# A change to a kernel

A Trainium2 kernel in raw Bass. Each change is traced through the code before it is run; then its result is given, and at the end why.

## The inputs

From the reference program:

~~~python
D_MODEL = 1024
BATCH = 1
SEQ = 256
DEPTH = 2
N_MIXERS = 2
N_A = (DEPTH + 1) // 2
N_B = DEPTH // 2
D_FF = 2816
LRU_WIDTH = D_MODEL
LRU_HEADS = 16
LRU_HEAD_DIM = LRU_WIDTH // LRU_HEADS
LRU_C = 8.0
CONV_WIDTH = 4
SG_WIDTH = D_MODEL
SG_HEADS = 8
SG_HEAD_DIM = SG_WIDTH // SG_HEADS
CHUNK = 128
NORM_EPS = 1e-6
N_META = 16
ATT_HEAD_DIM = 64
ATT_HEADS = D_MODEL // ATT_HEAD_DIM
ATT_KV_HEADS = ATT_HEADS // 8
ATT_WIDTH = ATT_HEADS * ATT_HEAD_DIM
ATT_KV_WIDTH = ATT_KV_HEADS * ATT_HEAD_DIM
WINDOW = 128
ATT_BLOCK = 128
ROT_DIM = ATT_HEAD_DIM // 4
ROPE_THETA = 500000.0
M_HEADS = 4
M_V_DIM = D_MODEL // M_HEADS
M_QK_DIM = M_V_DIM // 2
M_WIDTH = M_HEADS * M_V_DIM
M_QK_WIDTH = M_HEADS * M_QK_DIM
CHUNK_2 = 64
CONV_K = 4
MIX_WIDTH = ATT_WIDTH + M_WIDTH
SPLIT_SIZES = (ATT_WIDTH, ATT_KV_WIDTH, ATT_KV_WIDTH, ATT_WIDTH,
               M_QK_WIDTH, M_QK_WIDTH, M_WIDTH, M_HEADS, M_HEADS, M_WIDTH, M_WIDTH)
IN_WIDTH = sum(SPLIT_SIZES)
EPS = 1e-6
def setup_inputs(seed=0):
    out = dict(first_inputs(seed))
    for name, value in second_inputs(seed + 1).items():
        if name != "x":
            out[name + "_2"] = value
    return out
def setup_inputs(seed=0):
    import zlib
    import numpy as np
    out = dict(_drawn_inputs(seed))
    spreads = {}
    factors = {'rec_gate_a_b': 8.0,
     'rec_gate_x_b': 8.0,
     'sg_v_norm': 3.509,
     'norm_g_2': 8.0,
     'attn_q_norm_g_2': 8.0,
     'attn_k_norm_g_2': 8.0,
     'attn_sink_2': 8.0,
     'mlstm_conv_b_2': 46.096,
     'mlstm_b_i_2': 64.0,
     'mlstm_out_norm_g_2': 8.0}
    for name, (base, spread) in spreads.items():
        noise = np.random.default_rng([zlib.crc32(name.encode()), seed]).standard_normal(out[name].shape)
        drawn = base * np.exp(spread * noise) if base else spread * noise
        out[name] = __import__('jax').numpy.asarray(drawn.astype(out[name].dtype))
    for name, factor in factors.items():
        out[name] = (out[name] * factor).astype(out[name].dtype)
    return out
~~~

## The kernel

This version passes the check below. Parts that the changes do not touch are left out, as marked.

~~~python
import numpy as np
import concourse.bass as bass
from concourse import mybir
from contextlib import ExitStack
P = 128
D = 1024
NC8 = D // P
SEQ = 256
META = 16
L = META + SEQ
FF = 2816
NF = FF // P
DEPTH = 2
KU = 4
CU = 256
# ... lines 16 to 20 left out
ATT_H, DH, M_H, QK_D = 16, 64, 4, 128
# ... lines 22 to 24 left out
AW = 3 * P
LT = [(0, 128), (128, 256), (256, 272)]
NT = len(LT)
TAIL = 16
# ... lines 29 to 34 left out
_at = 0
for _n, _w in CONST_W.items():
    CONST_AT[_n] = _at
    _at += _w
CONST_ALL = _at
def constants():
# ... lines 41 to 48 left out
    c["tmask"][:] = NEG * hidden(2 * P + i[:, None] % TAIL, np.arange(L)[None])
    c["mmask"][:] = BIG * (i[None] < i[:, None])
    half = ROT // 2
    for h0 in (0, DH):
# ... lines 53 to 55 left out
    c["swap"][i, (i + DH) % P] = 1
    c["head_mean"][i, i // DH] = 1.0 / DH
# ... lines 58 to 60 left out
    for h0 in (0, DH):
# ... lines 62 to 64 left out
    for k in range(NC8 + 1):
        for e in range(2):
            c["sel"][2 * k + e, k * P + e * DH:k * P + (e + 1) * DH] = 1
    return np.concatenate([c[n] for n in CONST_W], 1)
PAR = {}
for _t, _rows in enumerate([
# ... lines 71 to 79 left out
def plan():
    units, pairs, phases = [], [], {}
    def phase(name, src, layer, rows, cols):
        ub, pb = len(units), len(pairs)
        for c0 in cols:
            ks = []
            k = 0
            while k < rows:
                n = min(KU, rows - k) if rows - k != 6 else 3
                ks.append((k, n))
                k += n
            pairs.append([(len(units) + j, k0, n) for j, (k0, n) in enumerate(ks)])
            units.extend((src, layer, k0, n, c0) for k0, n in ks)
        phases[name] = (ub, pb, len(cols))
# ... lines 94 to 112 left out
UNITS, PAIRS, PHASES = plan()
STREAM = ("kv", "mif", "aq", "mqk", "mv", "mo", "ag", "mg")
STREAM_UNITS = sum(2 * PHASES[n + "0"][2] for n in STREAM)
ITEMS = [(g, hd) for g in range(2) for hd in [None, *range(8 * g, 8 * g + 8)]]
VISITS = {u: [] for u in range(STREAM_UNITS)}
VISITS[4].append(("msq", 0))
for _c in range(8):
    VISITS[6 + 2 * (_c // 2)].append(("msq", _c + 1))
VISITS[13].append(("rs", 0))
# ... lines 122 to 135 stand in the diff
                attn_q_norm_g_2, attn_k_norm_g_2, attn_sink_2, mlstm_conv_w_2, mlstm_conv_b_2, mlstm_b_i_2,
                mlstm_b_f_2, mlstm_out_norm_g_2, w_out_2, out):
    fp32, fp32r = mybir.dt.float32, mybir.dt.float32r
    ALU, ACT = mybir.AluOpType, mybir.ActivationFunctionType
    MUL, ADD, SUB, MAX, MIN = ALU.mult, ALU.add, ALU.subtract, ALU.max, ALU.min
# ... lines 141 to 144 left out
    with ExitStack() as ctx:
        def sb(name, shape, dt=fp32):
            return ctx.enter_context(nc.sbuf_tensor(name, shape, dt))
        def sem(name):
            return ctx.enter_context(nc.semaphore(name))
# ... lines 150 to 159 left out
        ones = sb("ones", [P, P])
# ... lines 161 to 169 left out
        bank = [ctx.enter_context(nc.psum_tensor(f"bank{i}", [P, 512], fp32)) for i in range(8)]
# ... lines 171 to 198 left out
        mvt = region(3, D)
        prob = region(2, AW)
        score = region(2, MW)
        pt = region(2, AW)
        va_t = region(3, P)
# ... lines 204 to 207 left out
        qc = pt[:, :, 0:L]
# ... lines 209 to 213 left out
        den_s = region(8, 4)
# ... lines 215 to 217 left out
        n_sq = pt[:, :, 0:L]
        gate_x, gate_t = prob[:, :, 0:L], region(2)
# ... lines 220 to 226 left out
        w_loaded = [sem(f"w_loaded{i}") for i in range(RING)]
        hi_made = sem("hi_made")
        lo_made = sem("lo_made")
        unit_done = sem("unit_done")
        first_done = sem("first_done")
        tile_read = sem("tile_read")
        act_hi = sem("act_hi")
        act_ready = sem("act_ready")
        act_new = sem("act_new")
        silu_done = sem("silu_done")
        gate_scaled = sem("gate_scaled")
        par_loaded, con_loaded, x_loaded, blk_loaded, sg_loaded = (
            sem(n) for n in ("par_loaded", "con_loaded", "x_loaded", "blk_loaded", "sg_loaded"))
        ones_set, zero_set = sem("ones_set"), sem("zero_set")
        par_t, par_ready = sem("par_t"), sem("par_ready")
        xt_done, xt_read = sem("xt_done"), sem("xt_read")
        sq_done, sum_done, rms_done, rstd_ready = (sem(n) for n in ("sq_done", "sum_done", "rms_done", "rstd_ready"))
        pool_ch = sem("pool_ch")
        dch = sem("dch")
        ach = sem("ach")
        final_new, fin_sq = sem("final_new"), sem("fin_sq")
        conv_new, gates_mm, gates_sig, ax_new, mult2, mult_new, rec_gelu, rec_bx = (
            sem(n) for n in ("conv_new", "gates_mm", "gates_sig", "ax_new", "mult2", "mult_new", "rec_gelu", "rec_bx"))
        decay_e = sem("decay_e")
        decay_v = sem("decay_v")
        sg_gelu, sg_sum, sg_rms, ws_tr, vt_tr, vt_read, sg_mm, sg_read, ws_read, sg_rs, sg_sqs = (
            sem(n) for n in ("sg_gelu", "sg_sum", "sg_rms", "ws_tr", "vt_tr", "vt_read", "sg_mm", "sg_read", "ws_read",
                             "sg_rs", "sg_sqs"))
        qsq_new, msq_mm, rs_new, rt_mm, rt_read, rot_mm, qc_new, q_ready = (
            sem(n) for n in ("qsq_new", "msq_mm", "rs_new", "rt_mm", "rt_read", "rot_mm", "qc_new", "q_ready"))
        cos_ready, kx_mm, kx_read, k_swapped = sem("cos_ready"), sem("kx_mm"), sem("kx_read"), sem("k_swapped")
        tail_new = sem("tail_new")
        s_mm, s_max, s_exp, s_rec, s_prob, s_tr, s_pt, s_pv, s_out = (
            sem(n) for n in ("s_mm", "s_max", "s_exp", "s_rec", "s_prob", "s_tr", "s_pt", "s_pv", "s_out"))
# ... lines 261 to 266 stand in the diff
        gate_act = sem("gate_act")
        ot_tr, ot_read, stored = sem("ot_tr"), sem("ot_read"), sem("stored")
        block = ctx.enter_context(nc.Block())
        NORMS = ["in01", "rec_b", "in02", "in11", "sg_b", "in12", "final", "kv0", "kv1"]
        def xview(t, k, n):
# ... lines 272 to 282 left out
        def _(sp):
# ... lines 284 to 298 left out
            for n, src in (("attn_q_norm_g_2", attn_q_norm_g_2), ("attn_k_norm_g_2", attn_k_norm_g_2)):
                t, r, k = PAR[n]
                for e in range(2):
                    sp.dma_start(par_rows[r:r + k, t, e * DH:(e + 1) * DH], src).then_inc(par_loaded, 16)
            def load(U, src, wait):
                n = UNITS[U][3]
                if wait is not None:
# ... lines 306 to 322 left out
            def gate_up(name):
                ub, pb, _ = PHASES[name]
                src, l, _, _, _ = UNITS[ub]
                cols = dram[src][l].rearrange("(s k p) (f j n) -> s f j p k n", k=KU, p=P, f=2, n=CU)
                first = 1 if ub == 0 else 0
                def turn(i):
                    for j in range(4):
                        U = ub + j
                        wait = U - RING + 1 + 4 * i
                        load(U, cols[j % 2, j // 2, i], None if isinstance(i, int) and wait <= 0 else wait)
# ... lines 333 to 338 left out
            for dst, src in ((blocks_a, rec_gate_a_w), (blocks_x, rec_gate_x_w)):
                for e in range(2):
                    sp.dma_start(dst[e * DH:(e + 1) * DH, :, e * DH:(e + 1) * DH],
# ... lines 342 to 345 left out
            for l in range(DEPTH):
                heads = attn_sink_2[l].rearrange("(g c e) -> g e c", g=2, e=2)
                for g in range(2):
                    for e in range(2):
                        src = heads[g, e].rearrange("(c o) -> c o", o=1).broadcast_to((4, TAIL))
                        dst = sink_tail[e * DH:(e + 1) * DH, 2 * l + g:2 * l + g + 1]
                        for c in range(4):
                            sp.dma_start(dst[c * TAIL:(c + 1) * TAIL, :], src[c:c + 1, :].rearrange("c t -> t c")).then_inc(sg_loaded, 16)
            sp.dma_start(sinks[:, :], attn_sink_2.rearrange("(o l) h -> o (l h)", o=1).broadcast_to((P, DEPTH * ATT_H))).then_inc(sg_loaded, 16)
            for g, src in enumerate((mlstm_b_i_2, mlstm_b_f_2)):
# ... lines 356 to 382 left out
        def _(pe):
            mm = nc.tensor.matmul
            def unit(U, k0, n, pair, npair_off, xs, N, first, last, ready, off, tiles=2, wide_x=False):
# ... lines 386 to 388 left out
                for m in range(tiles):
# ... lines 390 to 393 left out
                    for j in range(n):
                        k = k0 + j
                        if m == 0 and ready is not None:
# ... lines 397 to 402 left out
                        mm(acc, wh, xh, start=first and j == 0, stop=False)
                        mm(acc, wh, xl, start=False, stop=False)
                        i_ = mm(acc, wl, xh, start=False, stop=last and j == n - 1)
# ... lines 406 to 411 left out
            def pair(pr, xs, N, ready=None, after=None, tiles=2, wide_x=False):
                us = units_of(pr)
                for j, (U, k0, n) in enumerate(us):
                    unit(U, k0, n, pr, 0, xs, N, j == 0, j == len(us) - 1, ready, 0, tiles, wide_x)
                    if after is not None:
                        after(j)
            xs, ys = (x_hi, x_lo), (y_hi, y_lo)
            def norm_sum(n, T0):
                pe.wait_ge(sq_done, n + 1)
                mm(bank[4][:, T0:L], ones[:, :], sumsq[:, T0:L], start=True, stop=True).then_inc(sum_done, 1)
            def in_phase(name, n, ready):
# ... lines 423 to 426 left out
                with pe.Fori(1, FF // CU) as i:
                    off_half[0] = 4 * i
                    for p in range(2):
                        us = units_of(pb + p)
                        for j, (U, k0, nk) in enumerate(us):
# ... lines 432 to 463 left out
            for c in range(NC8):
# ... lines 465 to 467 left out
                mm(bank[4 + c % 4][:, 0:SEQ], blocks_a[:, c, :], rec_x[:, c, :], start=True, stop=True)
                mm(bank[4 + c % 4][:, SEQ:2 * SEQ], blocks_x[:, c, :], rec_x[:, c, :], start=True,
# ... lines 470 to 490 left out
            for t in range(2):
                i_ = mm(bank[4][:, t:t + 1], sumsq[:, META + t * P:META + (t + 1) * P], ones[:, 0:1], start=True, stop=True)
# ... lines 493 to 503 left out
            for c in range(NC8):
# ... lines 505 to 508 left out
                for t in range(2):
                    i_ = mm(bank[4 + c % 4][:, t * P:(t + 1) * P], v_tok[:, t, c * P:(c + 1) * P], ws_t[:, c, :],
# ... lines 511 to 519 left out
            for l in range(DEPTH):
                I0 = len(ITEMS) * l
                def msq(c):
                    n = 9 * l + c
                    if c == 0:
                        pe.wait_ge(rms_done, 8 + l)
                        if l:
                            pe.wait_ge(m_hm, M_H * l)
                    pe.wait_ge(qsq_new, n + 1)
                    for t, (a, b) in enumerate(LT):
                        at = NR * t + 2 * c
                        i_ = mm(bank[4][0:b - a, at:at + 2], qsq[:, n % 2, a:b], cst("head_mean"), start=True, stop=True)
                    i_.then_inc(msq_mm, 1)
                def rt():
                    pe.wait_ge(rs_new, l + 1)
                    for t, (a, b) in enumerate(LT):
                        i_ = tr(bank[5][0:NR, a:b], norms[0:b - a, 3, NR * t:NR * (t + 1)], ident[0:b - a, 0:b - a])
                    i_.then_inc(rt_mm, 1)
                def rot(c):
# ... lines 539 to 549 left out
                    mm(x1[:, 0:L], rot_g[:, 0 if c else 1, :], src, start=True, stop=True)
                    at = CONST_AT["sel"] + c * P
                    mm(x2[:, 0:L], con[0:NR, at:at + P], r_t[0:NR, :], start=True, stop=True).then_inc(rot_mm, 1)
                def kx():
                    pe.wait_ge(q_ready, 9 * l + 2)
                    mm(bank[4][:, 0:L], cst("swap"), k_att, start=True, stop=True)
                    for t, (a, b) in enumerate(LT):
                        tr(bank[5][0:b - a, t * P:(t + 1) * P], v_att[:, a:b], ident)
                    pe.wait_ge(g_exp, l + 1)
                    for t, (a, b) in enumerate(LT):
                        for w, r in enumerate((3, 5)):
                            at = 3 * P + 8 * t + 4 * w
# ... lines 562 to 589 stand in the diff
                        if v == 0:
                            pe.wait_ge(q_ready, 9 * (l + 1))
                        else:
                            pe.wait_ge(s_max, n)
                        if hd is None:
                            pe.wait_ge(tail_new, 2 * l + g + 1)
                            rows = slice(g * DH, (g + 1) * DH)
                            i_ = mm(bank[4][:, 0:L], q_tail[rows, g, :], k_att[rows, :], start=True, stop=True)
                        else:
                            e = hd % 2
                            rows = slice(e * DH, (e + 1) * DH)
                            kk = k_att if g == e else k_swap
                            qh = q[rows, hd // 2, :]
# ... lines 603 to 614 stand in the diff
                                i_ = tr(bank[5][0:TAIL, 2 * P:3 * P], p[:, 2 * P:2 * P + TAIL], ident)
                            else:
                                i_ = tr(bank[5][:, j * P:(j + 1) * P], p[:, j * P:(j + 1) * P], ident)
                        i_.then_inc(s_tr, 1)
                def mvt_chunk(c):
# ... lines 620 to 623 left out
                    for t, (a, b) in enumerate(LT):
                        i_ = tr(bank[6][0:b - a, t * P:(t + 1) * P], mv[:, c, a:b], ident)
                    i_.then_inc(mt_tr, 1)
                def ml(hd, stage):
                    n = M_H * l + hd
                    if stage == 0:
                        if hd == 0:
                            pe.wait_ge(qk_new, NC8 * (l + 1))
# ... lines 632 to 639 stand in the diff
                            i_ = mm(bank[5][0:b - a, MOFF[t]:MOFF[t] + L - a], qk[:, 4 + hd, a:b], qk[:, hd, a:L],
                                    start=True, stop=True)
                        i_.then_inc(m_qk, 1)
                    if stage == 1:
                        pe.wait_ge(m_pt_new, n + 1)
                        if hd == 0:
                            pe.wait_ge(mt_read, NC8 * (l + 1))
                            pe.wait_ge(s_out, 10 * (l + 1))
                        else:
                            pe.wait_ge(m_hm, n)
                        for w in range(2):
                            for t, (a, b) in enumerate(LT):
                                at = (2 * hd + w) * P
                                mm(bank[6 + w][:, a:L], mvt[0:b - a, t, at:at + P], m_pt[0:b - a, MOFF[t]:MOFF[t] + L - a],
                                   start=t == 0, stop=t == 2)
                        for j, (ja, jb) in enumerate(LT):
                            for t, (a, b) in enumerate(LT[:j + 1]):
                                at = MOFF[t] + ja - a
                                i_ = mm(bank[4][0:jb - ja, 400 + j:401 + j], m_pt[0:b - a, at:at + jb - ja],
                                        ones[0:b - a, 0:1], start=t == 0, stop=t == j)
# ... lines 660 to 672 stand in the diff
                do = dict(msq=msq, rs=lambda n: None, rt=lambda n: rt(), rot=rot, kx=lambda n: kx(), att=att,
                          silu=lambda n: None, mvt=mvt_chunk, ml=lambda hs: ml(*hs))
                u = [0]
                def visits(j):
                    if l == 0 and u[0] == 1:
                        for c in range(NC8):
                            pe.wait_ge(fin_sq, c + 1)
                            i_ = mm(bank[4][:, 0:L], ones[:, :], mv[:, c, :], start=c == 0, stop=c == NC8 - 1)
# ... lines 681 to 683 left out
                    for kind, n in VISITS[u[0]]:
                        do[kind](n)
# ... lines 686 to 705 left out
        def _(act):
# ... lines 707 to 716 left out
            def split_x(dst, k, N, src, scale=None):
                if scale is None:
                    i_ = nc.scalar.copy(xview(dst, k, N), src)
                else:
                    i_ = activation(xview(dst, k, N), src, ACT.Copy, scale=scale)
# ... lines 722 to 728 left out
            def gate_turn(pb, ub, i, first=None):
# ... lines 730 to 732 left out
                if first is not None:
# ... lines 734 to 739 left out
                for m in range(2):
                    act.wait_ge(tile_read, 2 * pb + 2 + m + 1 + o4)
                    if isinstance(i, int):
                        dst = xview(y_hi, 2 * i + m, SEQ)
                    else:
                        dst = y_hi[:, bass.ds(i * (2 * SEQ) + m * SEQ, SEQ)]
                        act.wait_ge(tile_read, 1)
                    nc.scalar.copy(dst, ffn_h[:, m, :]).then_inc(act_hi, 1)
# ... lines 748 to 752 left out
            def out_phase(name, g, N=SEQ, T0=META, before=None):
                ub, pb, npairs = PHASES[name]
                for p in range(npairs):
                    for U, _, _ in units_of(pb + p):
                        split_w(U + LEAD)
                        if before is not None:
                            before()
                            before = None
                    for m in range(2):
                        c = 2 * p + m
                        act.wait_ge(tile_read, 2 * (pb + p) + m + 1)
                        if g is not None:
# ... lines 765 to 848 left out
            for l in range(DEPTH):
                I0 = len(ITEMS) * l
# ... lines 851 to 857 left out
                def att(v):
                    if v < len(ITEMS):
                        g, hd = ITEMS[v]
                        n = I0 + v
# ... lines 862 to 865 left out
                        s, pr = score[:, i, :], prob[:, i, :]
                        nm, den, es = att_s[:, 3 * i + 1, :], att_s[:, 3 * i + 2, :], att_s[:, 6 + i, :]
                        sink = sink_tail[:, 2 * l + g:2 * l + g + 1] if hd is None else sinks[:, l * ATT_H + hd:l * ATT_H + hd + 1]
                        activation(es[:, 0:2], nm[:, 0:2], ACT.Exp, bias=sink)
                        if hd is None:
                            i_ = activation(pr[:, 0:L], s[:, 0:L], ACT.Exp, bias=nm[:, 0:1], accum_out=den[:, 0:1])
                        else:
# ... lines 873 to 893 stand in the diff
                    act.wait_ge(mt_tr, NC8 * l + c + 1)
                    nc.scalar.copy(mvt[:, 0:2, c * P:(c + 1) * P], bank[6][:, 0:2 * P].rearrange("p (t n) -> p t n", n=P))
                    nc.scalar.copy(mvt[0:TAIL, 2, c * P:(c + 1) * P], bank[6][0:TAIL, 2 * P:3 * P]).then_inc(mt_read, 1)
                def ml(hd, stage):
                    n = M_H * l + hd
                    if stage == 0:
                        act.wait_ge(m_bc, n + 1)
                        if n:
                            act.wait_ge(m_pt_new, n)
                        def e(t, x0, x1, src):
                            a, b = LT[t]
                            return activation(m_arg[0:b - a, MOFF[t] + x0 - a:MOFF[t] + x1 - a], src, ACT.Exp, scale=-1.0,
                                              bias=g_tok[0:b - a, t, hd:hd + 1])
                        act.wait_ge(m_arg_new, n + 1)
                        e(0, P, L, bank[4][:, P:L])
                        e(1, 2 * P, L, bank[4][:, 2 * P:L])
                        for t, (a, b) in enumerate(LT):
                            i_ = e(t, a, b, m_arg[0:b - a, MOFF[t]:MOFF[t] + b - a])
                        i_.then_inc(m_exp_new, 1)
                    if stage == 1:
                        act.wait_ge(m_num, n + 1)
                        for w in range(2):
                            i_ = activation(n_sq[:, w, :], bank[6 + w][:, 0:L], ACT.Square)
                        i_.then_inc(m_sq, 1)
                    if stage == 3:
                        act.wait_ge(m_bb, n + 1)
                        if n:
                            act.wait_ge(m_hm, n)
                        nc.scalar.copy(s_b, bank[5][:, 0:L]).then_inc(m_sb, 1)
# ... lines 923 to 929 stand in the diff
                        k = c if ph == "ag" else NC8 + c
                        act.wait_ge(act_new, 16 + 16 * l + k + 1)
                        src = q if ph == "ag" else mv
                        i_ = nc.scalar.copy(y_hi[:, k * L + T0:(k + 1) * L], src[:, c, T0:L])
                        i_.then_inc(act_hi, 1)
                u = 0
                later = None
                for ph in STREAM:
                    pb = PHASES[f"{ph}{l}"][1]
                    for p in range(PHASES[f"{ph}{l}"][2]):
                        for j, (U, _, _) in enumerate(units_of(pb + p)):
                            split_w(U + LEAD)
                            if later:
                                gate_chunks(*later)
                                later = None
                            if u == 1 and l == 0 or u == 0 and l == 1:
                                root(7 + l, 0)
                            if j == 1:
# ... lines 948 to 966 left out
                                if ph in ("ag", "mg"):
# ... lines 968 to 971 left out
                                    later = (ph, p)
                            for kind, n in VISITS[u]:
                                do[kind](n)
                            u += 1
                out_phase(f"proj{l}", (lambda c: pcol("norm_g_2", NC8 + c)) if l == 0 else None, N=L, T0=0,
                          before=lambda: gate_chunks(*later))
        @block.gpsimd
        def _(pool):
            nc.gpsimd.memset(ones[:, :], 1.0)
# ... lines 981 to 985 left out
            TT = nc.gpsimd.tensor_tensor
            chain = [0]
            def link(i_):
                chain[0] += 1
                i_.then_inc(pool_ch, 1)
                pool.wait_ge(pool_ch, chain[0])
# ... lines 992 to 1038 left out
            for l in range(DEPTH):
                I0 = len(ITEMS) * l
                def att(v):
                    if 1 <= v <= len(ITEMS):
                        g, hd = ITEMS[v - 1]
                        n = I0 + v - 1
                        i = (v - 1) % 2
                        pr, rec = prob[:, i, :], att_s[:, 8 + i, :]
                        TS = nc.gpsimd.tensor_scalar
                        pool.wait_ge(s_rec, n + 1)
                        if hd is None:
# ... lines 1050 to 1053 left out
                def msq(c):
# ... lines 1055 to 1060 left out
                    if c == 0 and l:
                        pool.wait_ge(m_hm, M_H * l)
# ... lines 1063 to 1071 left out
                for u in range(STREAM_UNITS):
                    for kind, n in VISITS[u]:
                        if kind in ("att", "msq", "rot"):
                            dict(att=att, msq=msq, rot=rot)[kind](n)
# ... lines 1076 to 1078 left out
        def _(dve):
            V = nc.vector
            TT, TS, STT = V.tensor_tensor, V.tensor_scalar, V.scalar_tensor_tensor
            chain = [0]
            def link(i_):
                chain[0] += 1
                i_.then_inc(dch, 1)
                dve.wait_ge(dch, chain[0])
# ... lines 1087 to 1095 left out
            def split_x(dst_lo, dst_hi, k, N, src, count, scale=None):
                dve.wait_ge(act_hi, count + 1)
                hi = xview(dst_hi, k, N).bitcast(fp32)
                if scale is None:
                    i_ = TT(xview(dst_lo, k, N), src, hi, SUB)
                else:
                    i_ = STT(out=xview(dst_lo, k, N), in0=src, scalar=scale, in1=hi, op0=MUL, op1=SUB)
# ... lines 1103 to 1120 left out
            def scaled(pr, m, dst, N, T0, off=0):
                wait_tile(pr, m, off)
                TT(dst, tile(pr, m, N), rstd[:, T0:L], MUL).then_inc(tile_read, 1)
            def gate_turn(pb, ub, i, f, count, first=None):
# ... lines 1125 to 1128 left out
                if first is not None:
# ... lines 1130 to 1150 left out
            def out_phase(name, g, count, half=0.5, N=SEQ, T0=META, before=None):
                ub, pb, npairs = PHASES[name]
                for p in range(npairs):
                    for U, _, _ in units_of(pb + p):
                        split_w(U + LEAD)
                        if before is not None:
                            before()
                            before = None
                    for m in range(2):
                        c = 2 * p + m
                        wait_tile(pb + p, m)
                        STT(out=h[:, c, T0:L], in0=tile(pb + p, m, N), scalar=half, in1=h[:, c, T0:L], op0=MUL,
# ... lines 1163 to 1177 left out
            link(STT(out=decay[:, 0, :], in0=lam, scalar=-1.0, in1=lam, op0=MUL, op1=MIN))
            def log1p(dst, e, t0, t1, t2):
# ... lines 1180 to 1184 left out
                for k in (15, 13, 11, 9, 7, 5, 3):
                    link(STT(out=t2, in0=t2, scalar=1.0 / k, in1=t1, op0=ADD, op1=MUL))
                link(STT(out=t2, in0=t2, scalar=1.0, in1=t0, op0=ADD, op1=MUL))
                link(TS(dst, t2, 2.0, None, MUL))
# ... lines 1189 to 1202 left out
            for p in range(4):
# ... lines 1204 to 1209 left out
                for k in range(4):
                    for m in range(2):
# ... lines 1212 to 1215 left out
                        else:
                            i_ = STT(out=rec_x[:, c, :], in0=src, scalar=w, in1=rec_x[:, c, :], op0=MUL, op1=ADD)
# ... lines 1218 to 1228 left out
            def mult_square(c):
# ... lines 1230 to 1233 left out
                STT(out=rec_p[:, c, 0:SEQ], in0=t, scalar=2.0, in1=ffn_h[:, c % 2, :], op0=MUL, op1=MUL).then_inc(mult2, 1)
# ... lines 1235 to 1283 left out
            for c in range(NC8):
                dve.wait_ge(sg_mm, c + 1)
                for t in range(2):
                    i_ = STT(out=sg_s[:, c, t * P:(t + 1) * P], in0=bank[4 + c % 4][:, t * P:(t + 1) * P],
# ... lines 1288 to 1303 left out
            for c in range(NC8):
                STT(out=h[:, c, META:L], in0=h[:, c, META:L], scalar=pcol("final_norm", c), in1=rstd[:, META:L], op0=MUL,
# ... lines 1306 to 1309 left out
            def rsqrt(y, x, t):
# ... lines 1311 to 1313 left out
                for _ in range(3):
                    link(TT(t, y, y, MUL))
                    link(STT(out=t, in0=t, scalar=-0.5, in1=x, op0=MUL, op1=MUL))
                    link(STT(out=y, in0=t, scalar=1.5, in1=y, op0=ADD, op1=MUL))
            link(V.memset(norms[:, :, :], 1.0))
            link(V.memset(den_s[:, :, :], 1.0))
            link(V.memset(g_tok[:, :, :], 0.0))
            for l in range(DEPTH):
                I0 = len(ITEMS) * l
                narrow = l == DEPTH - 1
                T0 = META if narrow else 0
                def tables():
                    gq, gk = pcol("attn_q_norm_g_2", l), pcol("attn_k_norm_g_2", l)
                    sc = DH ** -0.5
# ... lines 1328 to 1333 left out
                def gates_in(pr):
                    wait_tile(pr, 1)
                    b0 = bank[(2 * pr) % 4]
                    if l:
                        dve.wait_ge(m_hm, M_H * l)
# ... lines 1339 to 1343 left out
                    STT(out=g_row[0:4, 1, :], in0=g_row[0:4, 0, :], scalar=-1.0, in1=g_row[0:4, 0, :], op0=MUL,
                        op1=MIN).then_inc(g_nx, 1)
                def forget_rows():
                    dve.wait_ge(g_e, l + 1)
                    log1p(g_row[0:4, 5, :], g_row[0:4, 2, :], g_row[0:4, 1, :], exp_b[0:4, :], m_b[0:4, :])
                    link(STT(out=g_row[0:4, 1, :], in0=g_row[0:4, 0, :], scalar=0.0, in1=g_row[0:4, 5, :], op0=MIN, op1=SUB))
# ... lines 1350 to 1354 left out
                def rs():
# ... lines 1356 to 1358 left out
                    link(TS(norms[0:TAIL, 0, W:W + NR], bank[4][0:TAIL, W:W + NR], EPS, None, ADD))
                    rsqrt(norms[:, 3, :], norms[:, 0, :], norms[:, 1, :])
                    V.tensor_copy(norms[:, 2, :], norms[:, 3, :]).then_inc(rs_new, 1)
                def rot(c):
                    n = 9 * l + c
                    x1, x2 = (bank[6], bank[7]) if c % 2 == 0 else (bank[4], bank[5])
                    dst = k_att if c == 0 else q[:, c - 1, :]
# ... lines 1366 to 1370 left out
                    TT(dst, t, x2[:, 0:L], MUL).then_inc(q_ready, 1)
                def kx():
                    dve.wait_ge(kx_mm, l + 1)
                    V.tensor_copy(va_t[:, 0:2, :], bank[5][:, 0:2 * P].rearrange("p (t n) -> p t n", n=P))
                    V.tensor_copy(va_t[0:TAIL, 2, :], bank[5][0:TAIL, 2 * P:3 * P])
                    V.tensor_copy(g_tok[:, 0:2, :], bank[5][:, 3 * P:3 * P + 16].rearrange("p (t n) -> p t n", n=8))
                    V.tensor_copy(g_tok[0:TAIL, 2, :], bank[5][0:TAIL, 3 * P + 16:3 * P + 24]).then_inc(kx_read, 1)
                def att(v):
                    if v == 0:
                        dve.wait_ge(q_ready, 9 * (l + 1))
                        for g in range(2):
                            for e in range(2):
                                i_ = V.tensor_copy(
                                    q_tail[g * DH:(g + 1) * DH, g, e * DH:(e + 1) * DH].rearrange("p (c t) -> p c t", t=TAIL),
                                    q[e * DH:(e + 1) * DH, 4 * g:4 * g + 4, 2 * P:L])
                            i_.then_inc(tail_new, 1)
                    if v < len(ITEMS):
                        g, hd = ITEMS[v]
                        n = I0 + v
                        i = v % 2
                        s, mx, nm = score[:, i, :], att_s[:, 3 * i, :], att_s[:, 3 * i + 1, :]
                        sink = sink_tail[:, 2 * l + g:2 * l + g + 1] if hd is None else sinks[:, l * ATT_H + hd:l * ATT_H + hd + 1]
# ... lines 1393 to 1395 left out
                        if hd is None:
                            link(V.tensor_tensor_reduce(s[:, 0:L], bank[4][:, 0:L], cst("tmask"), 1.0, sink, ADD, MAX, mx[:, 0:1]))
                        else:
                            am = cst("amask")
                            V.tensor_tensor_reduce(s[:, 0:P], bank[4][:, 0:P], am[:, 0:P], 1.0, sink, ADD, MAX, mx[:, 0:1])
# ... lines 1401 to 1409 stand in the diff
                                          bank[7][:, 0:DH].rearrange("p (c t) -> p c t", t=TAIL)).then_inc(s_out, 1)
                        elif hd % 2:
                            dve.wait_ge(s_pv, n + 1)
                            V.tensor_copy(q[:, hd // 2, 0:2 * P], bank[7][:, 0:2 * P]).then_inc(s_out, 1)
                def att_later(v):
                    if v < len(ITEMS):
                        i = v % 2
                        dve.wait_ge(s_exp, I0 + v + 1)
                        link(TT(att_s[:, 10 + i, 0:2], att_s[:, 3 * i + 2, 0:2], att_s[:, 6 + i, 0:2], ADD))
                        V.reciprocal(att_s[:, 8 + i, 0:2], att_s[:, 10 + i, 0:2]).then_inc(s_rec, 1)
                def conv(p):
                    for k in range(1, 4):
                        for m in range(2):
# ... lines 1423 to 1426 left out
                            i_ = STT(out=qk[:, c, :], in0=pre[:, m, k:k + L], scalar=w, in1=qk[:, c, :], op0=MUL, op1=ADD)
# ... lines 1428 to 1431 left out
                def ml(hd, stage):
                    n = M_H * l + hd
                    if stage == 0:
                        dve.wait_ge(m_bc, n + 1)
                        if n:
                            dve.wait_ge(m_pt_new, n)
                        for t, (a, b) in enumerate(LT):
                            i_ = TT(m_arg[0:b - a, MOFF[t]:MOFF[t] + b - a], bank[4][0:b - a, a:b],
                                    con[0:b - a, CONST_AT["mmask"]:CONST_AT["mmask"] + b - a], ADD)
                        i_.then_inc(m_arg_new, 1)
                def ml_later(hd, stage):
                    n = M_H * l + hd
                    small = ((slice(0, P), slice(0, 2)), (slice(0, TAIL), slice(2, 3)))
                    if stage == 0:
# ... lines 1446 to 1450 left out
                        STT(out=m_pt[:, 0:W01], in0=bank[5][:, 0:W01], scalar=QK_D ** -0.5, in1=m_arg[:, 0:W01], op0=MUL,
                            op1=MUL)
                        STT(out=m_pt[0:TAIL, W01:MW], in0=bank[5][0:TAIL, W01:MW], scalar=QK_D ** -0.5,
                            in1=m_arg[0:TAIL, W01:MW], op0=MUL, op1=MUL).then_inc(m_pt_new, 1)
                    if stage == 1:
                        dve.wait_ge(m_num, n + 1)
                        for r, c in small:
                            i_ = TS(den_s[r, 0, c], bank[4][r, 400 + c.start:400 + c.stop], -1.0, None, MUL)
# ... lines 1459 to 1473 stand in the diff
                        link(TT(den_s[:, 5, 0:3], den_s[:, 3, 0:3], den_s[:, 1, 0:3], MUL))
                        if n:
                            dve.wait_ge(m_bb, n)
                        for j, (a, b) in enumerate(LT):
                            i_ = TS(diag[0:b - a, j, 0:b - a], ident[0:b - a, 0:b - a], den_s[0:b - a, 5, j:j + 1], 0.25,
                                    MUL, MUL)
                        i_.then_inc(m_diag, 1)
                    if stage == 3:
                        dve.wait_ge(m_sb, n + 1)
                        for w in range(2):
                            c = 2 * hd + w
                            t = gate_x2[:, w, :]
                            i_ = STT(out=t, in0=bank[6 + w][:, 0:L], scalar=pcol("mlstm_out_norm_g_2", l * NC8 + c),
                                     in1=s_b, op0=MUL, op1=MUL)
                        link(i_)
                        for w in range(2):
                            c = 2 * hd + w
                            dve.wait_ge(gate_act, G0 + c + 1)
                            i_ = STT(out=mv[:, c, T0:L], in0=mv[:, c, T0:L], scalar=1.0, in1=gate_x2[:, w, T0:L], op0=ADD,
# ... lines 1493 to 1496 left out
                def gated(ph, p):
                    g = 1 if ph == "ag" else 2
                    for m in range(2):
                        dve.wait_ge(gate_act, G0 + 8 * g + 2 * p + m + 1)
                        i_ = STT(out=gate_x[:, m, T0:L], in0=gate_t[:, m, T0:L], scalar=1.0, in1=gate_x[:, m, T0:L], op0=ADD,
                                 op1=MUL)
                    link(i_)
                    for m in range(2):
                        c = 2 * p + m
                        if ph == "ag":
                            if m == 0:
                                dve.wait_ge(s_out, 10 * (l + 1))
                            i_ = STT(out=q[:, c, T0:L], in0=gate_x[:, m, T0:L], scalar=0.5, in1=q[:, c, T0:L], op0=MUL,
                                     op1=MUL)
                        else:
                            if m == 0:
                                dve.wait_ge(m_hm, M_H * l + p + 1)
                            i_ = TT(mv[:, c, T0:L], mv[:, c, T0:L], gate_x[:, m, T0:L], MUL)
                        i_.then_inc(act_new, 1)
                def gated_lo(ph, p):
                    for m in range(2):
# ... lines 1518 to 1520 left out
                        cols = slice(k * L + T0, (k + 1) * L)
                        src = q if ph == "ag" else mv
                        TT(y_lo[:, cols], src[:, c, T0:L], y_hi[:, cols].bitcast(fp32), SUB).then_inc(act_ready, 1)
                def nothing(n):
                    return None
                do = dict(msq=nothing, rs=lambda n: rs(), rt=nothing, rot=rot, kx=lambda n: kx(), att=att,
                          silu=nothing, mvt=nothing, ml=lambda hs: ml(*hs))
                do_later = dict(att=att_later, ml=lambda hs: ml_later(*hs))
                u = 0
                later, gate_later = [], None
                for ph in STREAM:
                    pb = PHASES[f"{ph}{l}"][1]
                    for p in range(PHASES[f"{ph}{l}"][2]):
                        pr = pb + p
                        for j, (U, _, _) in enumerate(units_of(pr)):
# ... lines 1536 to 1538 left out
                            for kind, n in later:
                                do_later[kind](n)
# ... lines 1541 to 1543 left out
                            later = []
# ... lines 1545 to 1574 left out
                                        scaled(pr, m, gate_x[:, m, T0:L], L - T0, T0)
                                    gate_later = (ph, p)
                            for kind, n in VISITS[u]:
                                for k_, n_ in later:
                                    do_later[k_](n_)
                                later = [(kind, n)] if kind in do_later else []
# ... lines 1581 to 1586 stand in the diff
                          SPLITS.get("x_kv1"), half=1.0, N=L - T0, T0=T0, before=rest)
            for g in range(4):
                t, c0 = g // 2, 4 * (g % 2)
                dve.wait_ge(ot_tr, g + 1)
                V.tensor_copy(orow[:, t, c0 * P:(c0 + 4) * P], bank[4 + g][:, :]).then_inc(ot_read, 1)
# ... lines 1592 to 1597 left out
def kernel(**inputs):
# ... lines 1599 to 1606 left out
    args = [nc.dram_tensor(n, a.shape, _mybir.dt.from_np(a.dtype), kind="ExternalInput").ap() for n, a in arrays.items()]
    for i, (shape, dtype) in enumerate(_OUTS):
        args.append(nc.dram_tensor(f"out_{i}_dram", shape, _mybir.dt.from_np(_np.dtype(dtype)), kind="ExternalOutput").ap())
# ... lines 1610 to 1612 left out
~~~

## The check

Each version is built for the chip and then run in the instruction-level simulator with its race detector on. The run must end, and the outputs must be finite and agree with the reference within bounds. A version can fail by a data race, a semaphore race, a deadlock, NaN or inf, wrong values, a read of memory that it has not written, or a refusal by the build. The simulator fills memory that was never written with NaN and refuses most reads of bytes that still belong to an earlier tile.

## Change 1, to the kernel above

~~~diff
--- before.py
+++ after.py
@@ -122,14 +122,16 @@
 VISITS[14].append(("rt", 0))
 for _u, _cs in ((15, [0]), (16, [1, 2]), (17, ["kx", 3]), (18, [4, 5]), (19, [6, 7, 8])):
     VISITS[_u] += [("kx", 0) if c == "kx" else ("rot", c) for c in _cs]
-for _v in range(len(ITEMS) + 2):
-    VISITS[20 + _v * 16 // (len(ITEMS) + 2)].append(("att", _v))
-VISITS[21].append(("silu", 0))
+for _p in range(4):
+    VISITS[14 + 2 * _p].insert(0, ("silu", _p))
+ATT_STEPS = len(ITEMS) + 3
+for _v in range(ATT_STEPS):
+    VISITS[20 + _v * 16 // ATT_STEPS].append(("att", _v))
 for _c in range(8):
     VISITS[22 + 2 * (_c // 2)].append(("mvt", _c))
 for _h in range(M_H):
-    for _s in range(4):
-        VISITS[35 + 4 * _h + _s].append(("ml", (_h, _s)))
+    for _s, _at in enumerate((0, 2, 3, 5)):
+        VISITS[min(35 + 4 * _h + _at, STREAM_UNITS - 1)].append(("ml", (_h, _s)))
 def build_stack(nc: bass.Bass, consts, x, ffn1_norm, ffn1_w_in, ffn1_w_out, mix_norm, ffn2_norm, ffn2_w_in, ffn2_w_out,
                 rec_w_in, rec_conv_w, rec_conv_b, rec_gate_a_w, rec_gate_a_b, rec_gate_x_w, rec_gate_x_b, rec_lambda,
                 rec_w_out, sg_w_in, sg_v_norm, sg_w_s, sg_b_s, sg_w_out, final_norm, meta_2, norm_g_2, w_in_2,
@@ -261,6 +263,7 @@
         g_nx, g_e, g_cm, g_exp = (sem(n) for n in ("g_nx", "g_e", "g_cm", "g_exp"))
         tap0, conv2_new, qk_new = sem("tap0"), sem("conv2_new"), sem("qk_new")
         mt_tr, mt_read = sem("mt_tr"), sem("mt_read")
+        ms_read = sem("ms_read")
         m_bc, m_qk, m_arg_new, m_exp_new, m_pt_new, m_num, m_sq, m_den, m_ms, m_diag, m_bb, m_sb, m_hm = (
             sem(n) for n in ("m_bc", "m_qk", "m_arg_new", "m_exp_new", "m_pt_new", "m_num", "m_sq", "m_den", "m_ms",
                              "m_diag", "m_bb", "m_sb", "m_hm"))
@@ -562,28 +565,6 @@
                             i_ = tr(bank[5][0:b - a, at:at + 4], g_row[0:4, r, a:b], ident[0:4, 0:4])
                     i_.then_inc(kx_mm, 1)
                 def att(v):
-                    if v >= 2:
-                        g, hd = ITEMS[v - 2]
-                        n = I0 + v - 2
-                        vc = slice(g * DH, (g + 1) * DH)
-                        p = pt[:, v % 2, :]
-                        pe.wait_ge(s_pt, n + 1)
-                        if hd is None:
-                            if n > 0:
-                                pe.wait_ge(s_out, (n // 9) * 5)
-                            for e in range(2):
-                                o, cols = bank[7][e * DH:(e + 1) * DH, 0:DH], slice(e * DH, (e + 1) * DH)
-                                mm(o, va_t[:, 0, vc], p[:, 0:P][:, cols], start=True, stop=False)
-                                mm(o, va_t[:, 1, vc], p[:, P:2 * P][:, cols], start=False, stop=False)
-                                i_ = mm(o, va_t[0:TAIL, 2, vc], p[0:TAIL, 2 * P:3 * P][:, cols], start=False, stop=True)
-                        else:
-                            e = hd % 2
-                            if e == 0:
-                                pe.wait_ge(s_out, (n // 9) * 5 + 1 + (n % 9 - 1) // 2)
-                            o = bank[7][e * DH:(e + 1) * DH, :]
-                            mm(o[:, 0:2 * P], va_t[:, 0, vc], p[:, 0:2 * P], start=True, stop=False)
-                            i_ = mm(o[:, P:2 * P], va_t[:, 1, vc], p[:, 2 * P:3 * P], start=False, stop=True)
-                        i_.then_inc(s_pv, 1)
                     if v < len(ITEMS):
                         g, hd = ITEMS[v]
                         n = I0 + v
@@ -603,12 +584,34 @@
                             mm(bank[4][:, 0:P], qh[:, 0:P], kk[rows, 0:P], start=True, stop=True)
                             i_ = mm(bank[4][:, P:3 * P], qh[:, P:2 * P], kk[rows, 0:2 * P], start=True, stop=True)
                         i_.then_inc(s_mm, 1)
-                    if 1 <= v <= len(ITEMS):
-                        g, hd = ITEMS[v - 1]
-                        n = I0 + v - 1
-                        p = prob[:, (v - 1) % 2, :]
+                    if v >= 3:
+                        g, hd = ITEMS[v - 3]
+                        n = I0 + v - 3
+                        vc = slice(g * DH, (g + 1) * DH)
+                        p = pt[:, (v - 3) % 2, :]
+                        pe.wait_ge(s_pt, n + 1)
+                        if hd is None:
+                            if n > 0:
+                                pe.wait_ge(s_out, (n // 9) * 5)
+                            for e in range(2):
+                                o, cols = bank[7][e * DH:(e + 1) * DH, 0:DH], slice(e * DH, (e + 1) * DH)
+                                mm(o, va_t[:, 0, vc], p[:, 0:P][:, cols], start=True, stop=False)
+                                mm(o, va_t[:, 1, vc], p[:, P:2 * P][:, cols], start=False, stop=False)
+                                i_ = mm(o, va_t[0:TAIL, 2, vc], p[0:TAIL, 2 * P:3 * P][:, cols], start=False, stop=True)
+                        else:
+                            e = hd % 2
+                            if e == 0:
+                                pe.wait_ge(s_out, (n // 9) * 5 + 1 + (n % 9 - 1) // 2)
+                            o = bank[7][e * DH:(e + 1) * DH, :]
+                            mm(o[:, 0:2 * P], va_t[:, 0, vc], p[:, 0:2 * P], start=True, stop=False)
+                            i_ = mm(o[:, P:2 * P], va_t[:, 1, vc], p[:, 2 * P:3 * P], start=False, stop=True)
+                        i_.then_inc(s_pv, 1)
+                    if 2 <= v <= len(ITEMS) + 1:
+                        g, hd = ITEMS[v - 2]
+                        n = I0 + v - 2
+                        p = prob[:, v % 2, :]
                         pe.wait_ge(s_prob, n + 1)
-                        if v >= 2:
+                        if v >= 3:
                             pe.wait_ge(s_pt, n)
                         for j in range(3):
                             if hd is None and j == 2:
@@ -632,8 +635,7 @@
                             pe.wait_ge(s_max, I0 + len(ITEMS))
                             pe.wait_ge(s_pt, I0 + len(ITEMS))
                         else:
-                            pe.wait_ge(m_diag, n)
-                            pe.wait_ge(m_sb, n)
+                            pe.wait_ge(ms_read, n)
                         mm(bank[4][:, 0:L], ident[0:4, hd:hd + 1].broadcast_to((4, P)), g_row[0:4, 4, :], start=True,
                            stop=True).then_inc(m_bc, 1)
                         for t, (a, b) in enumerate(LT):
@@ -660,13 +662,16 @@
                         i_.then_inc(m_num, 1)
                     if stage == 2:
                         pe.wait_ge(m_sq, n + 1)
+                        pe.wait_ge(m_den, n + 1)
                         for j, (a, b) in enumerate(LT):
                             for w in range(2):
-                                i_ = mm(bank[5][0:b - a, 408 + j:409 + j], n_sq[:, w, a:b], ones[:, 0:1], start=w == 0,
+                                i_ = mm(bank[4][0:b - a, 408 + j:409 + j], n_sq[:, w, a:b], ones[:, 0:1], start=w == 0,
                                         stop=w == 1)
                         i_.then_inc(m_ms, 1)
                     if stage == 3:
                         pe.wait_ge(m_diag, n + 1)
+                        if hd < M_H - 1:
+                            pe.wait_ge(m_pt_new, n + 2)
                         for j, (a, b) in enumerate(LT):
                             i_ = mm(bank[5][:, a:b], ones[0:b - a, :], diag[0:b - a, j, 0:b - a], start=True, stop=True)
                         i_.then_inc(m_bb, 1)
@@ -873,21 +878,21 @@
                             activation(pr[:, 0:P], s[:, 0:P], ACT.Exp, bias=nm[:, 0:1], accum_out=den[:, 0:1])
                             i_ = activation(pr[:, P:AW], s[:, P:AW], ACT.Exp, bias=nm[:, 1:2], accum_out=den[:, 1:2])
                         i_.then_inc(s_exp, 1)
-                    if 1 <= v <= len(ITEMS):
-                        g, hd = ITEMS[v - 1]
-                        n = I0 + v - 1
+                    if 2 <= v <= len(ITEMS) + 1:
+                        g, hd = ITEMS[v - 2]
+                        n = I0 + v - 2
                         act.wait_ge(s_tr, n + 1)
-                        if v >= 3:
+                        if v >= 4:
                             act.wait_ge(s_pv, n - 1)
-                        dst = pt[:, (v - 1) % 2, :]
+                        dst = pt[:, v % 2, :]
                         if hd is None:
                             nc.scalar.copy(dst[:, 0:2 * P], bank[5][:, 0:2 * P])
                             i_ = nc.scalar.copy(dst[0:TAIL, 2 * P:AW], bank[5][0:TAIL, 2 * P:AW])
                         else:
                             i_ = nc.scalar.copy(dst, bank[5][:, 0:AW])
                         i_.then_inc(s_pt, 1)
-                def silu():
-                    for c in range(NC8):
+                def silu(p):
+                    for c in (2 * p, 2 * p + 1):
                         act.wait_ge(conv2_new, NC8 * l + c + 1)
                         activation(qk[:, c, :], qk[:, c, :], ACT.Silu).then_inc(qk_new, 1)
                 def mvt_chunk(c):
@@ -923,7 +928,7 @@
                 def nothing(n):
                     return None
                 do = dict(msq=nothing, rs=nothing, rt=lambda n: rt(), rot=nothing, kx=lambda n: kx(), att=att,
-                          silu=lambda n: silu(), mvt=mvt_chunk, ml=lambda hs: ml(*hs))
+                          silu=silu, mvt=mvt_chunk, ml=lambda hs: ml(*hs))
                 def gate_chunks(ph, p):
                     for m in range(2):
                         c = 2 * p + m
@@ -1401,9 +1406,9 @@
                             link(V.tensor_tensor_reduce(s[:, P:AW], bank[4][:, P:AW], am[:, P:AW], 1.0, sink, ADD, MAX,
                                                         mx[:, 1:2]))
                         TS(nm[:, 0:2], mx[:, 0:2], -1.0, None, MUL).then_inc(s_max, 1)
-                    if v >= 2:
-                        g, hd = ITEMS[v - 2]
-                        n = I0 + v - 2
+                    if v >= 3:
+                        g, hd = ITEMS[v - 3]
+                        n = I0 + v - 3
                         if hd is None:
                             dve.wait_ge(s_pv, n + 1)
                             V.tensor_copy(q[:, 4 * g:4 * g + 4, 2 * P:L],
@@ -1459,15 +1464,17 @@
                         link(i_)
                         for r, c in small:
                             i_ = TT(den_s[r, 0, c], bank[4][r, 400 + c.start:400 + c.stop], den_s[r, 0, c], MAX)
-                        link(i_)
+                        i_.then_inc(m_den, 1)
+                        dve.wait_ge(m_den, n + 1)
                         link(TT(den_s[:, 0, 0:3], den_s[:, 0, 0:3], g_tok[:, :, 4 + hd], MAX))
                         link(V.reciprocal(den_s[:, 1, 0:3], den_s[:, 0, 0:3]))
                     if stage == 2:
                         dve.wait_ge(m_ms, n + 1)
                         for r, c in small:
-                            i_ = STT(out=den_s[r, 2, c], in0=bank[5][r, 408 + c.start:408 + c.stop], scalar=1.0 / 256,
+                            i_ = STT(out=den_s[r, 2, c], in0=bank[4][r, 408 + c.start:408 + c.stop], scalar=1.0 / 256,
                                      in1=den_s[r, 1, c], op0=MUL, op1=MUL)
-                        link(i_)
+                        i_.then_inc(ms_read, 1)
+                        dve.wait_ge(ms_read, n + 1)
                         link(TT(den_s[:, 2, 0:3], den_s[:, 2, 0:3], den_s[:, 1, 0:3], MUL))
                         link(TS(den_s[:, 2, 0:3], den_s[:, 2, 0:3], EPS, None, ADD))
                         rsqrt(den_s[:, 3, 0:3], den_s[:, 2, 0:3], den_s[:, 4, 0:3])
@@ -1581,6 +1588,8 @@
                                 do[kind](n)
                             u += 1
                 def rest():
+                    for kind, n in later:
+                        do_later[kind](n)
                     gated(*gate_later)
                     gated_lo(*gate_later)
                 out_phase(f"proj{l}", (lambda c: pcol("norm_g_2", NC8 + c)) if l == 0 else None,
~~~

### Trace

1. The hunks in order.
- VISITS: `silu` becomes four visits (14, 16, 18, 20, inserted first). Attention gets 21 steps instead of 20. The ml stages move to offsets 0, 2, 3, 5, clamped to `STREAM_UNITS - 1`.
- New semaphore `ms_read`.
- PE att: PV goes from lag 2 to lag 3 and transposes from lag 1 to lag 2 (`prob`, `pt`, banks 4, 5, 7).
- PE ml: stage 0 waits `ms_read`, stage 2 uses bank 4 columns 408 to 410 after `m_den`, and stage 3 also waits `m_pt_new`.
- ACT att: copy at lag 2. ACT `silu(p)`.
- DVE att: output at lag 3.
- DVE ml_later: increments of `m_den` and `ms_read`, reads from bank 4.
- `rest()` flushes `later`.

2. Visit numbers. With two units for each 256-column pair, kv and mif have one pair each and the other six phases four, so 26 pairs give 52 units: aq 4–11, mqk 12–19, mv 20–27, mo 28–35, ag 36–43, mg 44–51. Attention step v sits at `20 + v*16//21`: v=0 at 20, v=19 at 34, v=20 at 35. The ml order is (0,0) 35, (0,1) 37, (0,2) 38, (1,0) 39, (0,3) 40, (1,1) 41, (1,2) 42, (2,0) 43, (1,3) 44, (2,1) 45, (2,2) 46, (3,0) 47, (2,3) 48, (3,1) 49, (3,2) 50, and (3,3) at min(52,51)=51. Within visit 35, att 20 is appended before ml (0,0). No two stages of one head swap.

3. Silu. ACT waits `conv2_new, NC8 * l + c + 1` for c = 2p, 2p+1, and `qk_new` still reaches 8 per layer for `pe.wait_ge(qk_new, NC8 * (l + 1))`. Could ACT at visit 14 wait on a convolution that DVE reaches only after later ACT work? Pair p's second unit is 13+2p, so silu comes one unit after its data. The call of `conv(p)` is in left-out lines. If it falls in unit 13+2p, or early in 14+2p, ACT's earlier `split_w` has already run and nothing circles. A later call would deadlock; no printed line shows one. This stays a residual risk.

4. Attention on PE. For v=0 and 1 only scores run. v=2 does score 2 and then transpose 0 from `prob[:, 0, :]` (`v % 2`, same parity as item v-2). v=3 does score 3, PV 0 after `s_pt >= 1`, then transpose 1 after `s_prob >= 2` and `s_pt >= 1`, so bank 5 has been copied out. At v=10, PV 7 waits `s_pt >= 8` and transpose 8 waits `s_pt >= 8`. At v=18: PV 15, transpose 16. v=19: PV 16, transpose 17. v=20: PV 17. All 18 items are covered.

5. The pt slots. ACT copies item v-2 into `pt[:, v % 2, :]`, the slot PV of item v-4 read. Its wait is `s_pv, n - 1` with n = I0+v-2, which is I0+v-3, the count after item v-4. At v=4 that is I0+1, item 0 done. PE performs that PV in step v-1, so the wait can be met. For v=2,3 the older users of pt (qc, n_sq) lie behind q_ready and the previous layer's `m_hm`.

6. Bank 7. Head 2 is item 3, processed by PE at v=6, and waits `s_out >= 0*5+1+1 = 2`. DVE has posted the tail's at v=3 and item 2's at v=5, after their `s_pv` waits. Item 9 at v=12 waits 5, and item 8's output was copied at v=11. The total is 10 by v=20, as `pe.wait_ge(s_out, 10 * (l + 1))` needs. The `q` columns DVE overwrites for an odd head were last read by scores three steps earlier; those it overwrites for a tail item were last read by DVE's own copy into `q_tail` at v=0.

7. The prob slots. ACT exp of item v writes `prob[v%2]` while PE now transposes item v-2 in the same step v. Before the change ACT's own `s_tr` wait in step v-1 already covered item v-2; now that wait covers only item v-3. Is there another wait before the exp? It would be in lines 862–865, which are left out. A wait there on `s_tr, n - 1` would close it, with no cycle: PE's transpose of v-2 needs s_max of v-1, s_pt of v-3 and s_prob of v-2, none from exp v. With no such wait it would be a race. The `rec` slot, read by pool for item v-2, hangs on the same line. This cannot be settled from the printed lines.

8. Bank 4 in ml. Stage 0 writes columns 0:272; ACT and DVE read them before `m_exp_new` and `m_arg_new`. Stage 1 writes 400–402 after `m_pt_new`, and DVE reads them in two passes, the second ending in `m_den`. Stage 2 waits `m_den, n + 1` before writing 408–410 of the same bank, so no bank collision with DVE's reads. DVE reads 408–410 and increments `ms_read`; the next head's stage 0 waits `ms_read, n`. Stage 2's `start` clears written-bits only, as the Trainium skill's PSUM page states, and the sums at 400 are finished, so their data survive.

9. Bank 5. MW is 272+144+16 = 432 columns. Stage 0 of head 1 (visit 39) overwrites head 0's products; DVE read those before `m_pt_new` 1, which stage 1 already awaited. Stage 3 of head 0 (visit 40) then overwrites head 1's products and waits `m_pt_new, n + 2` = 2, DVE's reading of head 1. Head 2's stage 0 at 43 must follow ACT's copy of head 0's broadcast: `ms_read >= 2` is posted by DVE after its ml_later(0,3), which waited `m_sb` 1. That closes the removed `m_sb` wait. The removed `m_diag` wait guarded the old bank-5 ms read, now covered by `ms_read`.

10. Deadlock of the interleave. At visit 39 PE waits `ms_read` 1, produced by DVE at unit 39's start from `m_ms` of visit 38. ml_later(1,0) runs on DVE at unit 40's start, needing ACT's exps of visit 39 and PE's products of visit 39; PE's stage 3 at 40 follows. Stage 1 of head 1 at 41 waits `m_hm` 1, from ml_later(0,3) at unit 41's start, needing ACT's `m_sb` from visit 40. The chain moves forward only.

11. Other ml buffers. `m_arg` is rewritten by DVE after its own read (`m_pt_new, n`). `m_pt` for head 1 is written after DVE waited `m_num` 1. `n_sq` for head 1 follows `m_num` 2, and PE issues that after stage 2 of head 0; the skill's tensor page states matmuls complete in program order. `diag` waits `m_bb, n`. Whether `s_b` or `gate_x2` share bytes with `m_arg` or `m_pt`, now live together, is in left-out lines.

12. The end. (3,3) at 51 leaves `later` pending; `rest` runs it before `gated`, whose mg p=3 waits `m_hm, M_H * l + 4`. ACT's `m_sb` was issued at visit 51, before its `gate_chunks`. For p=2, head 2's stage 3 is at 48 and its later part at 49, before that pair's gating. At layer end `m_den` and `ms_read` have each counted 4, matching n = M_H*l+hd. Each has one incrementing line and its waits are exact counts.

13. Weighing. Every printed chain closes. The riskiest new access is stage 3's write of bank 5 over the next head's products, closed by `pe.wait_ge(m_pt_new, n + 2)`. What remains is unseen: the exp's wait on `prob` first (a data race if absent), then the silu position (deadlock) and region aliasing. The forecast is a pass.

Verdict before the run: it passes the check (chance of passing: 76 in 100).

### Result

The version passed the check.

## Why change 1 passed

A near version deadlocked:

~~~text
DeadlockException: Deadlock detected!
simulate(): machine quiescent with 55 timeline(s) still parked — deadlock:
  core 0 I-11613: parked on SemWait { wait: SyncWait { sync_type: semaphore, id: 111, ant_name: Some("act_new"), wait_mode: sem_ge_imm, wait_value: Some(31), wait_reg: None }, receive_overhead_ns: 8 }
  core 0 I-12738: parked on SemWait { wait: SyncWait { sync_type: semaphore, id: 108, ant_name: Some("tile_read"), wait_mode: sem_ge_imm, wait_value: Some(309), wait_reg: None }, receive_overhead_ns: 35 }
[cut]
~~~

From that version to this one:

~~~diff
--- before.py
+++ after.py
@@ -1589,4 +1589,6 @@
                             u += 1
                 def rest():
+                    for kind, n in later:
+                        do_later[kind](n)
                     gated(*gate_later)
                     gated_lo(*gate_later)
~~~

The easiest place to break is the last stage of the last mLSTM head. Offset 5 for `_h` = 3 gives 35 + 12 + 5 = 52, and `min(..., STREAM_UNITS - 1)` puts it at visit 51, the last unit. DVE leaves the stage's second half in `later`, which is normally run at the start of the next unit; here none follows. In the kernel before the change that stage stood at 50, so unit 51 flushed it.

The added loop `for kind, n in later: do_later[kind](n)` in `rest()` runs it before `gated(*gate_later)`, whose mg pair 3 waits `m_hm, M_H * l + p + 1`, that is 4 in layer 0.

The near version lacks only that loop. DVE would likely park on `m_hm` while the work that raises it is never issued. The printed park on `act_new` at 31 fits: `16 + 16 * l + k + 1` gives k = 14 in layer 0, chunk 6 of mg, the first chunk of pair 3, which `gated` posts after that wait. The `tile_read` park at 309 is likely downstream; the message is cut and names no engine. The rule comes from the code: deferred work must be issued before a wait on its result in the same queue.

On a chip. No chip run of this version is shown, and a pass in the simulator leaves that open.

The trace in hindsight. The forecast was right. Step 12 decided it: it found the pending `later` at visit 51, the flush in `rest`, and the `m_hm` wait behind it, the place where the near version, which lacks only that flush, deadlocks; its printed lines show the `act_new` park and not the one on `m_hm`. Steps 3, 7 and 11 rested on left-out lines: the call of `conv(p)`, the waits ahead of the exp into `prob`, and the sharing of `s_b` and `gate_x2`. The pass shows that the simulator found no deadlock and no race there; it does not show which unseen lines do the work. Step 13 named the bank 5 write as riskiest, and no run without `pe.wait_ge(m_pt_new, n + 2)` is printed.

To carry over. When a change moves a stage with a deferred second half into the last slot of a schedule, check that the leftover is issued after the loop and before the first wait on its result in the same engine's queue.
